# A change to a kernel

A Trainium2 kernel in Tile for eight cores. Each change is traced through the code before it is run; then its result is given, and at the end why.

## The inputs

From the reference program:

~~~python
D_MODEL = 1024
BATCH = 1
SEQ = 1024
DEPTH = 1
EPS = 1e-6
NEG_INF = -1e30
Q_BLOCK = 128
MLA_HEADS = 8
MLA_NOPE = 64
MLA_ROPE = 32
MLA_V = 64
MLA_Q_RANK = 384
MLA_KV_RANK = 256
ROPE_THETA = 10000.0
NSA_HEADS = 8
NSA_KV_HEADS = 2
NSA_REP = NSA_HEADS // NSA_KV_HEADS
NSA_DH = 64
L_CMP = 32
D_CMP = 16
CMP_HID = 128
L_SEL = 64
N_SEL = 16
W_WIN = 512
D_MIX = MLA_HEADS * MLA_V + NSA_HEADS * NSA_DH
NSA_KV = NSA_KV_HEADS * NSA_DH
D_IN = MLA_Q_RANK + MLA_KV_RANK + MLA_ROPE + NSA_HEADS * NSA_DH + 6 * NSA_KV + 3 * NSA_HEADS
D_FF = 2816
CONV_W = 3
kernel_name = 'mla_nsa_hybrid_convffn'
_drawn_inputs = setup_float32
def setup_float32(seed: int = 0) -> dict:
    key = jax.random.key(0)
    ks = jax.random.split(key, 20)
    f32 = jnp.float32
    L = DEPTH
    def nrm(k, shape, fan_in):
        return jax.random.normal(k, shape, f32) * (fan_in ** -0.5)
    def gain(k, shape):
        return 1.0 + 0.01 * jax.random.normal(k, shape, f32)
    return {
        'x': jax.random.normal(ks[0], (BATCH, SEQ, D_MODEL), f32),
        'attn_norm': gain(ks[1], (L, D_MODEL)),
        'w_in': nrm(ks[2], (L, D_MODEL, D_IN), D_MODEL),
        'q_norm': gain(ks[3], (L, MLA_Q_RANK)),
        'kv_norm': gain(ks[4], (L, MLA_KV_RANK)),
        'w_uq': nrm(ks[5], (L, MLA_Q_RANK, MLA_HEADS * (MLA_NOPE + MLA_ROPE)), MLA_Q_RANK),
        'w_ukv': nrm(ks[6], (L, MLA_KV_RANK, MLA_HEADS * (MLA_NOPE + MLA_V)), MLA_KV_RANK),
        'cmp_pos_k': 0.1 * jax.random.normal(ks[7], (L, L_CMP, NSA_DH), f32),
        'cmp_pos_v': 0.1 * jax.random.normal(ks[8], (L, L_CMP, NSA_DH), f32),
        'cmp_k_w1': nrm(ks[9], (L, L_CMP, NSA_DH, CMP_HID), L_CMP * NSA_DH),
        'cmp_k_w2': nrm(ks[10], (L, CMP_HID, NSA_DH), CMP_HID),
        'cmp_v_w1': nrm(ks[11], (L, L_CMP, NSA_DH, CMP_HID), L_CMP * NSA_DH),
        'cmp_v_w2': nrm(ks[12], (L, CMP_HID, NSA_DH), CMP_HID),
        'w_o': nrm(ks[13], (L, D_MIX, D_MODEL), D_MIX),
        'ffn_norm': gain(ks[14], (L, D_MODEL)),
        'w_up': nrm(ks[15], (L, D_MODEL, 2 * D_FF), D_MODEL),
        'conv_w': nrm(ks[16], (L, CONV_W, 2 * D_FF), CONV_W),
        'conv_b': 0.01 * jax.random.normal(ks[17], (L, 2 * D_FF), f32),
        'w_down': nrm(ks[18], (L, D_FF, D_MODEL), D_FF),
        'final_norm': gain(ks[19], (D_MODEL,)),
    }
def setup_float32(seed=0):
    import zlib
    import numpy as np
    out = dict(_drawn_inputs(seed))
    spreads = {}
    factors = {'attn_norm': 8.0,
     'q_norm': 8.0,
     'kv_norm': 8.0,
     'cmp_pos_k': 8.0,
     'ffn_norm': 32.247,
     'conv_b': 32.195,
     'final_norm': 32.258,
     'cmp_pos_v': 8.0}
    for name, (base, spread) in spreads.items():
        noise = np.random.default_rng([zlib.crc32(name.encode()), seed]).standard_normal(out[name].shape)
        drawn = base * np.exp(spread * noise) if base else spread * noise
        out[name] = jnp.asarray(drawn.astype(out[name].dtype))
    for name, factor in factors.items():
        out[name] = (out[name] * factor).astype(out[name].dtype)
    return out
def setup_inputs():
    return {k: jnp.asarray(v).astype(jnp.bfloat16) for k, v in setup_float32(0).items()}
~~~

## The kernel

This version passes the check below. Parts that the changes do not touch are left out, as marked.

~~~python
from contextlib import ExitStack
import numpy as np
import ml_dtypes
import concourse.bass as bass
from concourse import mybir
BF = mybir.dt.bfloat16
F32 = mybir.dt.float32
F16 = mybir.dt.float16
AX = mybir.AxisListType
OP = mybir.AluOpType
AF = mybir.ActivationFunctionType
bf16 = ml_dtypes.bfloat16
MS = 256.0
S = 1024
D = 1024
NT = 8
DIN = 1976
H = 8
NCMP = 63
EPS = 1e-6
NEG = -1e30
NFF = 22
NA = 14
G8 = [list(range(8))]
C_CQ, C_CKV, C_KR, C_QN = 0, 384, 640, 672
C_KC, C_VC, C_KS, C_VS, C_KW, C_VW, C_GT = 1184, 1312, 1440, 1568, 1696, 1824, 1952
def input_shard_spec():
    return {}
def _tables():
# ... lines 30 to 45 left out
    cc = np.tile(np.concatenate([c, c], 0), (4, 1))
    ss = np.tile(np.concatenate([-s, s], 0), (4, 1))
    t["rope"] = np.concatenate(
        [cc.reshape(128, 8, 128).transpose(1, 0, 2), ss.reshape(128, 8, 128).transpose(1, 0, 2)],
        axis=2,
# ... lines 51 to 77 left out
def kernel(tc, ins, outs):
    nc = tc.nc
    ET = mybir.EngineType
    with tc.manual_schedule(engines={ET.PE, ET.Activation, ET.DVE, ET.SP}):
        _body(tc, nc, ins, outs)
def _body(tc, nc, ins, outs):
# ... lines 84 to 89 left out
    w_up = ins["w_up"][0].rearrange("(k p) c -> p k c", p=128)
    w_dn = ins["w_down"][0].rearrange("(k p) c -> p k c", p=128)
    w_o = ins["w_o"][0]
    pid = nc.sync.partition_id()
    V, SC, GP = nc.vector, nc.scalar, nc.gpsimd
    sd, ad = nc.sync.dma_start, nc.scalar.dma_start
    def mm(o, l, r, start, stop):
        nc.tensor.matmul(o, l, r, start=start, stop=stop, skip_group_check=True)
    def act(o, i, f, **kw):
        SC.activation(o, i, f, **kw)
    def row(a):
        return ins[a][0].rearrange("(a b) -> a b", b=128)
    with ExitStack() as es:
        P = es.enter_context(tc.tile_pool(name="P", bufs=1))
        gA = P.tile([128, 112], F32, name="gA")
# ... lines 105 to 109 left out
        cst = P.tile([128, 128 * 5 + 504 + 8], BF, name="cst")
# ... lines 111 to 113 left out
        id16 = P.tile([128, 128], F16, name="id16")
        x_sb = P.tile([128, D], BF, name="x_sb")
        xh = P.tile([2, D], BF, name="xh")
        selh = P.tile([2, 2], BF, name="selh")
        gB = P.tile([128, 88], F32, name="gB")
        gfin = P.tile([128, D], BF, name="gfin")
        WO = P.tile([128, 8, D], BF, name="WO")
        WUa = P.tile([128, 8, 2, NA * 128], BF, name="WUa")
        R3 = P.tile([128, 8, 130], BF, name="R3")
        S3 = P.tile([128, 8, 130], BF, name="S3")
        As = ExitStack()
        A = As.enter_context(tc.tile_pool(name="A", bufs=1, side="right"))
        R1 = A.tile([128, 8, 322], F16, name="R1")
        R2a = A.tile([128, 8, 384], F16, name="R2a")
        R2b = A.tile([128, 8, 264], BF, name="R2b")
        W1 = A.tile([128, 32, 128], BF, name="W1")
        w2k = A.tile([128, 64], BF, name="w2k")
        w2v = A.tile([128, 64], BF, name="w2v")
        posT = A.tile([128, 32], BF, name="posT")
        kcmp = A.tile([128, 64], F16, name="kcmp")
        vcmp = A.tile([64, 66], BF, name="vcmp")
        O = A.tile([128, 8, 128], BF, name="O")
        hb = A.tile([128, 2], F32, name="hb")
        AW = As.enter_context(tc.tile_pool(name="AW", bufs=2, side="right"))
        P1s = ExitStack()
        P1 = P1s.enter_context(tc.tile_pool(name="P1", bufs=1))
        WI = P1.tile([128, 8, DIN], BF, name="WI")
        WQ = P1.tile([128, 3, 768], BF, name="WQ")
        WQN = P1.tile([128, 3, 8, 64], BF, name="WQN")
        WQR = P1.tile([128, 3, 8, 32], BF, name="WQR")
        WKN = P1.tile([128, 2, 8, 64], BF, name="WKN")
        WQS = P1.tile([128, 3, 8, 32], BF, name="WQS")
        WKRS = P1.tile([128, 8, 32], BF, name="WKRS")
        WKV = P1.tile([128, 2, 1024], BF, name="WKV")
        S1 = P1.tile([128, 8, 322], F16, name="S1")
        S2a = P1.tile([64, 8, 384], F16, name="S2a")
        S2b = P1.tile([128, 8, 264], BF, name="S2b")
        rope = P1.tile([128, 256], F32, name="rope")
        graw1 = P1.tile([128, 128], BF, name="graw1")
        graw2 = P1.tile([128, 128], BF, name="graw2")
        praw = P1.tile([32, 2, 64], BF, name="praw")
        xn = P1.tile([128, D], F16, name="xn")
        nT = P1.tile([128, 8, 128], F16, name="nT")
        wz = P1.tile([128, 512], BF, name="wz")
        V.memset(wz[:], 0.0)
        sd(out=x_sb[:], in_=x[bass.ds(pid * 128, 128), :])
# ... lines 160 to 163 left out
        sd(out=cst[:, 0:256], in_=tb["cst"][:, 0:256])
        sd(out=graw1[16:19], in_=row("q_norm"))
        sd(out=graw1[19:21], in_=row("kv_norm"))
        sd(out=rope[:], in_=tb["rope"][bass.ds(pid, 1), :, :].rearrange("a p c -> (a p) c"))
        sd(out=WQ[:], in_=w_uq)
        sd(out=WKV[:], in_=w_ukv)
        sd(out=graw1[8:16], in_=row("ffn_norm"))
        sd(out=graw1[21:65], in_=row("conv_b"))
        cw = ins["conv_w"][0].rearrange("w (a b) -> w a b", b=128)
        sd(out=graw1[65:109], in_=cw[2])
        sd(out=graw2[0:44], in_=cw[0])
        sd(out=graw2[44:88], in_=cw[1])
# ... lines 176 to 182 left out
        sd(out=cst[:, 256:], in_=tb["cst"][:, 256:])
        sd(out=R2a[64:69, :, 0:128], in_=tb["qaug"][bass.ds(pid, 1), :, :].rearrange("a r (s f) -> (a r) s f", f=128))
        sd(out=R2a[64:69, :, 128:256], in_=tb["kaug"][:, :].rearrange("r (s f) -> r s f", f=128))
        sd(out=R2a[64:69, :, 256:384], in_=tb["kaugw"][:, :].rearrange("r (s f) -> r s f", f=128))
        sd(out=kcmp[64:69, :], in_=tb["caug"][:, :])
        sd(out=w2k[:], in_=ins["cmp_k_w2"][0])
        sd(out=w2v[:], in_=ins["cmp_v_w2"][0])
        sd(out=praw[:, 0, :], in_=ins["cmp_pos_k"][0])
        sd(out=praw[:, 1, :], in_=ins["cmp_pos_v"][0])
        s0 = (pid * 128 + 1022) % 1024
        sd(out=xh[:], in_=x[bass.ds(s0, 2), :])
        sd(out=selh[:], in_=tb["selh"][bass.ds(pid, 1), :, :].rearrange("a p c -> (a p) c"))
        PS1s = ExitStack()
        PS = PS1s.enter_context(tc.psum_pool(name="PS", bufs=1))
        PB = PS1s.enter_context(tc.psum_pool(name="PB", bufs=5))
        def warm(n):
            pw = PB.tile([128, 512], F32, name="pw", tag="pw", bufs=1)
            for _ in range(n):
                mm(pw[:], wz[:, 0:128], wz[:], True, True)
        warm(8)
        junk = S1[:].rearrange("p a b -> p (a b)")[:, 0:D]
        ssx = P1.tile([128, 1], F32, name="ssx")
        rsx = P1.tile([128, 1], F32, name="rsx")
        pg0 = PB.tile([128, 8], F32, name="pg0", tag="b")
        mm(pg0[:], graw1[0:8, :], id16[0:8, 0:8], True, True)
        V.tensor_copy(gA[:, 0:8], pg0[:])
        act(junk, x_sb[:], AF.Square, accum_out=ssx[:])
        act(rsx[:], ssx[:], AF.Ln, scale=1.0 / D, bias=epst)
        act(rsx[:], rsx[:], AF.Exp, scale=-0.5)
        warm(4)
        for a in range(2):
            V.tensor_scalar(xn[:, a * 512 : a * 512 + 512], x_sb[:, a * 512 : a * 512 + 512], rsx[:], None, OP.mult)
        kr3 = WI[:, :, 640:672].rearrange("p k (a b) -> p k a b", a=2)
        ws3 = WKRS[:].rearrange("p k (a b) -> p k a b", a=2)
        ptx = [PB.tile([128, 4, 128], F16, name="ptx%d" % a, tag="b") for a in range(2)]
        for k in range(8):
            nc.tensor.transpose(ptx[k // 4][:, k % 4, :], xn[:, k * 128 : k * 128 + 128], id16[:])
        V.tensor_tensor(nT[:, 0:4, :], ptx[0][:], gA[:, 0:4].unsqueeze(2).to_broadcast([128, 4, 128]), OP.mult)
        for k in range(4, 8):
            act(nT[:, k, :], ptx[1][:, k - 4, :], AF.Copy, scale=gA[:, k : k + 1])
        GP.tensor_copy(ws3[:, :, 0, :], kr3[:, :, 1, :])
        GP.tensor_copy(ws3[:, :, 1, :], kr3[:, :, 0, :])
        GP.memset(S1[96:128, :, 0:128], 0.0)
        GP.memset(S1[96:128, :, 128:256], MS)
        GP.memset(S1[:, :, 320:322], 1.0)
        z1 = PS.tile([128, 8, 128], F32, name="z1", tag="a")
        for c in range(5):
            for k in range(8):
                mm(z1[:, c, :], WI[:, k, c * 128 : c * 128 + 128], nT[:, k, :], k == 0, k == 7)
        for k in range(8):
            mm(z1[0:32, 5, :], WI[:, k, 640:672], nT[:, k, :], k == 0, k == 7)
# ... lines 234 to 237 left out
        for k in range(3):
            V.tensor_copy(WQN[:, k, :, :], qr4[:, k, :, 0:64])
            GP.tensor_copy(WQR[:, k, :, :], qr4[:, k, :, 64:96])
            GP.tensor_copy(WQS[:, k, :, 0:16], qr4[:, k, :, 80:96])
            GP.tensor_copy(WQS[:, k, :, 16:32], qr4[:, k, :, 64:80])
        pg = PB.tile([128, 512], BF, name="pg", tag="b")
        nc.tensor.transpose(pg[:, 0:109], graw1[0:109, :], ident[0:109, 0:109])
        nc.tensor.transpose(pg[:, 128:216], graw2[0:88, :], ident[0:88, 0:88])
        sq = P1.tile([128, 5, 128], BF, name="sq")
        act(sq[:, 0:3, :], z1[:, 0:3, :], AF.Square, scale=384.0 ** -0.5)
        act(sq[:, 3:5, :], z1[:, 3:5, :], AF.Square, scale=256.0 ** -0.5)
        V.tensor_copy(gA[:, 8:109], pg[:, 8:109])
        pr = PB.tile([128, 2, 128], F32, name="pr", tag="b")
        for c in range(3):
            mm(pr[:, 0, :], ones, sq[:, c, :], c == 0, c == 2)
        for c in range(2):
            mm(pr[:, 1, :], ones, sq[:, 3 + c, :], c == 0, c == 1)
        rq = P1.tile([128, 2, 128], F32, name="rq")
        act(rq[:], pr[:], AF.Ln, bias=epst)
        act(rq[:], rq[:], AF.Exp, scale=-0.5)
        t1 = P1.tile([128, 2, 128], F32, name="t1")
        cosb, sinb = rope[:, 0:128], rope[:, 128:256]
        krb = P1.tile([32, 1, 128], F16, name="krb")
# ... lines 261 to 266 left out
        cn = P1.tile([128, 5, 128], F16, name="cn")
        for c in range(5):
            V.scalar_tensor_tensor(cn[:, c, :], z1[:, c, :], gA[:, 16 + c : 17 + c], rq[:, c // 3, :], OP.mult, OP.mult)
        pqr = PB.tile([128, 4, 128], F32, name="pqr", tag="b")
        for t in range(2):
            for k in range(3):
                mm(pqr[:, t, :], WQR[:, k, 4 * t : 4 * t + 4, :].rearrange("p a b -> p (a b)"), cn[:, k, :], k == 0, k == 2)
            for k in range(3):
                mm(pqr[:, 2 + t, :], WQS[:, k, 4 * t : 4 * t + 4, :].rearrange("p a b -> p (a b)"), cn[:, k, :], k == 0, k == 2)
        pq = PB.tile([128, 4, 128], F32, name="pq", tag="b")
        for t in range(4):
            for k in range(3):
                mm(pq[:, t, :], WQN[:, k, 2 * t : 2 * t + 2, :].rearrange("p a b -> p (a b)"), cn[:, k, :], k == 0, k == 2)
        pk = PB.tile([128, 4, 128], F32, name="pk", tag="b")
        for t in range(4):
            for k in range(2):
                mm(pk[:, t, :], WKN[:, k, 2 * t : 2 * t + 2, :].rearrange("p a b -> p (a b)"), cn[:, 3 + k, :], k == 0, k == 1)
        pv = PB.tile([128, 8, 64], F32, name="pv", tag="b")
        for k in range(2):
            mm(pv[:], cn[:, 3 + k, :], kv4[:, k, :, 64:128], k == 0, k == 1)
        t2 = P1.tile([128, 4, 128], F32, name="t2")
        V.tensor_tensor(t2[:, 0:2, :], pqr[:, 0:2, :], cosb.unsqueeze(1).to_broadcast([128, 2, 128]), OP.mult)
        V.tensor_tensor(t2[:, 2:4, :], pqr[:, 2:4, :], sinb.unsqueeze(1).to_broadcast([128, 2, 128]), OP.mult)
        S1r = S1[64:96, :, 0:128].rearrange("p (t e) f -> p t e f", e=4)
# ... lines 291 to 294 left out
        for j in range(4):
            eng = GP if j < 2 else V
            eng.tensor_tensor(S1r[:, :, j, :], t2[32 * j : 32 * j + 32, 0:2, :], t2[32 * j : 32 * j + 32, 2:4, :], OP.add)
        SC.copy(S1k[:, :, 0, :], pk[0:64])
        V.tensor_copy(S1k[:, :, 1, :], pk[64:128])
        SC.copy(S1[:, :, 256:320], pv[:])
        with tc.collective(replica_groups=G8, shared_outs=[R1[:]], sems=1) as cc:
            inc = cc.remote_dma_broadcast_einops(R1[:], S1[:], remote_sem=cc.sems[0], rearrange="R p S f -> S p R f")
            cc.wait_inc(cc.sems[0], inc, acquire=[R1[:]])
        V.tensor_copy(W1[0:1, 0, 0:1], S1[0:1, 7, 319:320])
        V.tensor_copy(W1[64:65, 0, 0:1], S1[0:1, 7, 319:320])
        sd(out=W1[0:64], in_=ins["cmp_k_w1"][0].rearrange("l d e -> d l e"))
        sd(out=W1[64:128], in_=ins["cmp_v_w1"][0].rearrange("l d e -> d l e"))
        GP.memset(S2b[:, :, 192:193], 1.0)
        GP.memset(S2b[:, :, 257:258], 1.0)
        GP.memset(S2b[:, :, 261:264], 0.0)
        nq = PB.tile([128, 4, 128], F32, name="nq", tag="b")
        for t in range(4):
            for k in range(8):
                mm(nq[:, t, :], WI[:, k, C_QN + t * 128 : C_QN + t * 128 + 128], nT[:, k, :], k == 0, k == 7)
        S2q = S2a[:, :, 0:128].rearrange("p (t e) f -> p t e f", e=2)
        nk = PB.tile([128, 4, 128], F32, name="nk", tag="b")
        for i, c in enumerate((C_KC, C_VC, C_KS, C_KW)):
            for k in range(8):
                mm(nk[:, i, :], WI[:, k, c : c + 128], nT[:, k, :], k == 0, k == 7)
        nv = PB.tile([128, 512], F32, name="nv", tag="b")
        for k in range(8):
            mm(nv[:, 0:128], nT[:, k, :], WI[:, k, C_VS : C_VS + 128], k == 0, k == 7)
        for k in range(8):
            mm(nv[:, 128:280], nT[:, k, :], WI[:, k, C_VW : C_VW + 152], k == 0, k == 7)
        SC.copy(S2q[:, :, 0, :], nq[0:64])
        V.tensor_copy(S2q[:, :, 1, :], nq[64:128])
        V.tensor_copy(gB[:], pg[:, 128:216])
        cp = [SC.copy, V.tensor_copy]
        for g in range(2):
            r = slice(64 * g, 64 * g + 64)
            cp[g](S2b[0:64, 4 * g, 0:128], nk[r, 0, :])
            cp[g](S2b[64:128, 4 * g, 0:128], nk[r, 1, :])
        for g in range(2):
            r = slice(64 * g, 64 * g + 64)
            cp[g](S2a[:, 4 * g, 128:384].rearrange("p (a b) -> p a b", a=2), nk[r, 2:4, :])
            V.tensor_copy(
                S2a[:, 4 * g + 1 : 4 * g + 4, 128:384], S2a[:, 4 * g : 4 * g + 1, 128:384].to_broadcast([64, 3, 256])
            )
        for g in range(2):
# ... lines 340 to 343 left out
            V.tensor_copy(
                S2b[:, 4 * g + 1 : 4 * g + 4, 0:258], S2b[:, 4 * g : 4 * g + 1, 0:258].to_broadcast([128, 3, 258])
            )
        SC.copy(S2b[:, :, 258:261], nv[:, 256:280].rearrange("p (h c) -> p h c", c=3))
        with tc.collective(replica_groups=G8, shared_outs=[R2a[:], R2b[:]], sems=1) as cc:
            inc = cc.remote_dma_broadcast_einops(R2a[0:64], S2a[:], remote_sem=cc.sems[0], rearrange="R p S f -> S p R f")
            inc += cc.remote_dma_broadcast_einops(R2b[:], S2b[:], remote_sem=cc.sems[0], rearrange="R p S f -> S p R f")
            cc.wait_inc(cc.sems[0], inc, acquire=[R2a[:], R2b[:]])
        V.tensor_copy(WO[0:1, 0, 0:1], S2b[0:1, 0, 258:259])
        V.tensor_copy(WO[64:65, 0, 0:1], S2b[64:65, 0, 258:259])
        sd(out=WO[0:64], in_=w_o[0:512, :].rearrange("(h p) c -> p h c", p=64))
        sd(out=WO[64:128], in_=w_o[512:1024, :].rearrange("(h p) c -> p h c", p=64))
        sd(out=gfin[:], in_=ins["final_norm"][:].unsqueeze(0).to_broadcast([128, D]))
        pgp = PB.tile([128, 32], BF, name="pgp", tag="b")
        nc.tensor.transpose(pgp[:], praw[:].rearrange("p a b -> p (a b)"), ident[0:32, 0:32])
        V.tensor_copy(posT[:], pgp[:])
        PS1s.close()
        P1s.close()
        PD = es.enter_context(tc.tile_pool(name="PD", bufs=1, reuse_waits="tile"))
        WD = PD.tile([128, NFF, D], BF, name="WD")
        WUb = PD.tile([128, 8, 2, (NFF - NA) * 128], BF, name="WUb")
        def up_piece(c, b, gate=None):
            t, base = (WUa, 0) if c < NA else (WUb, NA)
            o = b * 2816 + c * 128
            dst = t[:, :, b, (c - base) * 128 : (c - base + 2) * 128]
            if gate is not None:
                GP.tensor_copy(dst[0:1, 0, 0:1], gate)
            sd(out=dst, in_=w_up[:, :, o : o + 256])
        def dn_piece(c, n, gate=None):
            if gate is not None:
                GP.tensor_copy(WD[0:1, c, 0:1], gate)
            sd(out=WD[:, c : c + n, :], in_=w_dn[:, c : c + n, :])
        pieces = []
        for c in range(0, 10, 2):
            pieces += [lambda g, c=c: up_piece(c, 0, g), lambda g, c=c: up_piece(c, 1, g)]
        PAs = ExitStack()
        PX = PAs.enter_context(tc.psum_pool(name="PX", bufs=2))
        PY = PAs.enter_context(tc.psum_pool(name="PY", bufs=2))
        PZ = PAs.enter_context(tc.psum_pool(name="PZ", bufs=2))
        gat = A.tile([128, 8, 3], F32, name="gat")
        osum = A.tile([128, 8, 64], F32, name="osum")
        class Br:
            pass
        def mk(tag, q, k, v, mrow, scale, win, norm):
            b = Br()
            b.q, b.k, b.v, b.mrow, b.scale, b.win, b.norm = q, k, v, mrow, scale, win, norm
            b.nm = A.tile([128, 8], BF, name="nm" + tag)
            return b
        def p1_step(b, qt):
            lo = max(0, qt - 4) if b.win else 0
            ps = PX.tile([128, 1024], F32, name="ps", tag="ps")
            for c0 in range(lo, qt + 1, 4):
                c1 = min(c0 + 4, qt + 1)
                o0, o1 = (c0 - lo) * 128, (c1 - lo) * 128
                last = c1 == qt + 1
                lowm = b.win and qt >= 4 and c0 == lo
                mm(ps[:, o0:o1], b.q(qt, qt + 1), b.k(c0, c1), True, not (last or lowm))
                if lowm:
                    mm(ps[:, 0:128], ident, maskw, False, not last)
                if last:
                    mm(ps[:, o1 - 128 : o1], ident, mask1, False, True)
            n = (qt + 1 - lo) * 128
            V.tensor_reduce(b.nm[:, qt : qt + 1], ps[:, 0:n], axis=AX.X, op=OP.max)
            return 0.07 + n / 960.0
        def pm_step(b, g):
            pm = PY.tile([128, 512], F32, name="pm", tag="st")
            for qt in range(4 * g, 4 * g + 4):
                mm(pm[0:1, (qt % 4) * 128 : (qt % 4) * 128 + 128], b.nm[:, qt : qt + 1], nident, True, True)
            SC.copy(b.mrow(g), pm[0:1, :].rearrange("p (a f) -> p a f", a=4))
            return 0.55
        pend = []
        def flush(n):
            while len(pend) > n:
                pend.pop(0)()
        def p2_step(b, g, kt):
            if kt == 0:
                b.acc = PZ.tile([128, 4, 65], F32, name="acc", tag="acc")
            q0 = max(kt, 4 * g)
            q1 = min(kt + 5, 4 * g + 4) if b.win else 4 * g + 4
            st = PY.tile([128, 512], F32, name="st", tag="st")
            n = (q1 - q0) * 128
            diag = kt >= 4 * g
            wlow = b.win and 4 * g <= kt + 4 < 4 * g + 4
            mm(st[:, 0:n], b.k(kt, kt + 1), b.q(q0, q1), True, not (diag or wlow))
            if diag:
                mm(st[:, 0:128], mask1, ident, False, not wlow)
            if wlow:
                mm(st[:, n - 128 : n], maskw, ident, False, True)
            pt = AW.tile([128, 512], BF, name="pt", tag="pt", bufs=4)
            act(pt[:, 0:n], st[:, 0:n], AF.Exp, scale=b.scale)
            acc = b.acc
            def pv():
                for qt in range(q0, q1):
                    mm(acc[:, qt % 4, :], pt[:, (qt - q0) * 128 : (qt - q0) * 128 + 128], b.v(kt),
                       kt == 0 and qt == q0, kt == qt)
                if kt == 4 * g + 3:
                    b.norm(acc, g)
            pend.append(pv)
            flush(2)
            return 0.1 + n / 1200.0
        def bc(r):
            return r.unsqueeze(2).to_broadcast([128, 4, 64])
        def norm_mla(acc, g):
            rec = AW.tile([128, 4], F32, name="rec", tag="rec")
            V.reciprocal(rec[:], acc[:, :, 64])
            V.tensor_tensor(O[:, 4 * g : 4 * g + 4, 0:64], acc[:, :, 0:64], bc(rec[:]), OP.mult)
        def norm_nsa(gi, final):
            def f(acc, g):
                gs = slice(4 * g, 4 * g + 4)
                rec = AW.tile([128, 4], F32, name="rec", tag="rec")
                V.reciprocal(rec[:], acc[:, :, 64])
                V.tensor_tensor(rec[:], rec[:], gat[:, gs, gi], OP.mult)
                if final:
                    for qt in range(4 * g, 4 * g + 4):
                        V.scalar_tensor_tensor(
                            O[:, qt, 64:128], acc[:, qt % 4, 0:64], rec[:, qt % 4 : qt % 4 + 1], osum[:, qt, :],
                            OP.mult, OP.add,
                        )
                    transposes(g)
                else:
                    tmp = AW.tile([128, 4, 64], F32, name="tmp", tag="tmp")
                    V.tensor_tensor(tmp[:], acc[:, :, 0:64], bc(rec[:]), OP.mult)
                    GP.tensor_tensor(osum[:, gs, :], tmp[:], osum[:, gs, :], OP.add)
            return f
        def transposes(g):
            po = PY.tile([128, 4, 128], BF, name="po", tag="st")
            for qt in range(4):
                nc.tensor.transpose(po[:, qt, :], O[:, 4 * g + qt, :], ident)
            V.tensor_copy(S3[:, 4 * g : 4 * g + 2, 2:130], po[:, 0:2, :])
            SC.copy(S3[:, 4 * g + 2 : 4 * g + 4, 2:130], po[:, 2:4, :])
            n = 4 if g == 0 else 3
            V.tensor_copy(S3[:, 4 * g + 1 : 4 * g + 1 + n, 0:2], po[:, 0:n, 126:128])
        GP.memset(S3[:, 0:1, 0:2], 0.0)
        def comp_a():
            ph = PX.tile([128, 1024], F32, name="ph", tag="ps")
            for l in range(32):
                mm(ph[:, 66:67], W1[0:64, l, :], posT[0:64, l : l + 1], l == 0, l == 31)
                mm(ph[:, 578:579], W1[64:128, l, :], posT[64:128, l : l + 1], l == 0, l == 31)
            V.tensor_copy(hb[:], ph[:].rearrange("p (a b) -> p a b", a=2)[:, :, 66])
            ph = PX.tile([128, 1024], F32, name="ph", tag="ps")
            kcv = R2b[:, :, 0:128].rearrange("p s (n l) -> p s n l", l=16)
            for l in range(32):
                for b in range(2):
                    o = 512 * b + (1 if l < 16 else 0)
                    r = slice(64 * b, 64 * b + 64)
                    mm(ph[:, o : o + 64], W1[r, l, :], kcv[r, :, :, l % 16], l == 0, l == 31)
            hu = A.tile([128, 2, 63], F32, name="hu")
            for b in range(2):
                V.tensor_scalar(hu[:, b, :], ph[:, 512 * b + 1 : 512 * b + 64], hb[:, b : b + 1], None, OP.add)
            ha = A.tile([128, 2, 63], F32, name="ha")
            GP.tensor_tensor(ha[:], hu[:], hu[:], OP.mult)
            GP.tensor_scalar(ha[:], ha[:], 0.044715, 1.0, OP.mult, OP.add)
            GP.tensor_tensor(ha[:], ha[:], hu[:], OP.mult)
            GP.tensor_scalar(ha[:], ha[:], -26.0, None, OP.max)
            GP.tensor_scalar(gat[:], R2b[:, :, 258:261], -42.0, None, OP.max)
            comp_a.h = (hu, ha)
            return 0.5
        def comp_b():
            hu, ha = comp_a.h
            act(gat[:], gat[:], AF.Exp, scale=-1.0)
            act(gat[:], gat[:], AF.Ln, bias=onef)
            act(gat[:], gat[:], AF.Exp, scale=-1.0)
            act(ha[:], ha[:], AF.Exp, scale=-2.0 * float(np.sqrt(2.0 / np.pi)))
            act(ha[:], ha[:], AF.Ln, bias=onef)
            act(ha[:], ha[:], AF.Exp, scale=-1.0)
            hg = A.tile([128, 2, 63], BF, name="hg")
            GP.tensor_tensor(hg[:], ha[:], hu[:], OP.mult)
            comp_a.hg = hg
            return 1.0
        def comp_c():
            hg = comp_a.hg
            pc = PY.tile([128, 512], F32, name="pc", tag="st")
            mm(pc[0:64, 0:63], w2k[:], hg[:, 0, :], True, True)
            mm(pc[0:63, 128:192], hg[:, 1, :], w2v[:], True, True)
            V.tensor_copy(kcmp[0:64, 0:63], pc[0:64, 0:63])
            GP.memset(vcmp[:, 64:66], 1.0)
            V.tensor_copy(vcmp[0:63, 0:64], pc[0:63, 128:192])
            return 0.3
        def comp_d():
            psc = PX.tile([128, 1024], F32, name="psc", tag="ps")
# ... lines 524 to 526 left out
            cm = A.tile([128, 8], F32, name="cm")
            cpr = A.tile([128, 8, 63], BF, name="cpr")
# ... lines 529 to 534 left out
        def comp_e():
            cpr = comp_a.cpr
            ptc = PY.tile([64, 8, 128], BF, name="ptc", tag="st")
            for qt in range(8):
                nc.tensor.transpose(ptc[0:63, qt, :], cpr[:, qt, :], ident)
            pcT = A.tile([64, 8, 128], BF, name="pcT")
            SC.copy(pcT[0:63], ptc[0:63])
            comp_a.pcT = pcT
            return 1.0
        def comp_f():
            pcT = comp_a.pcT
            for g in range(2):
                gs = slice(4 * g, 4 * g + 4)
                acc = PZ.tile([128, 4, 65], F32, name="accc", tag="acc")
                for qt in range(4 * g, 4 * g + 4):
                    mm(acc[:, qt % 4, :], pcT[0:63, qt, :], vcmp[0:63, 0:65], True, True)
                rec = AW.tile([128, 4], F32, name="rec", tag="rec")
                V.reciprocal(rec[:], acc[:, :, 64])
                V.tensor_tensor(rec[:], rec[:], gat[:, gs, 0], OP.mult)
                V.tensor_tensor(rec[:], rec[:], valid[:, gs], OP.mult)
                V.tensor_tensor(osum[:, gs, :], acc[:, :, 0:64], bc(rec[:]), OP.mult)
            return 0.0
        bm = mk("m", lambda a, b: R1[0:97, a:b, 0:128], lambda a, b: R1[0:97, a:b, 128:256],
                lambda k: R1[:, k, 256:321], lambda g: R1[96:97, 4 * g : 4 * g + 4, 0:128],
                96.0 ** -0.5, False, norm_mla)
        bs = mk("s", lambda a, b: R2a[0:69, a:b, 0:128], lambda a, b: R2a[0:69, a:b, 128:256],
                lambda k: R2b[:, k, 128:193], lambda g: R2a[64:65, 4 * g : 4 * g + 4, 0:128],
                0.125, False, norm_nsa(1, False))
        bw = mk("w", lambda a, b: R2a[0:97, a:b, 0:128], lambda a, b: R2a[0:97, a:b, 256:384],
                lambda k: R2b[:, k, 193:258], lambda g: R2a[96:97, 4 * g : 4 * g + 4, 0:128],
                0.125, True, norm_nsa(2, True))
        s1 = []
        for bi, b in enumerate((bm, bs, bw)):
            for qt in range(8):
# ... lines 569 to 571 left out
                if qt == 4:
                    s1.append(("pm", b, 0))
        s1.append(("pm", bw, 1))
        s2 = []
        for b in (bm, bs, bw):
            for g in range(2):
                s2 += [("p2", b, g, kt) for kt in range(4 * g + 4)]
            if b is bm:
                s2 += [("f", f) for f in (comp_a, comp_b, comp_c, comp_d, comp_e)]
        i = next(i for i, u in enumerate(s2) if u[0] == "p2" and u[1] is bs)
        s2.insert(i + 2, ("f", comp_f))
        done = set()
        t1_, t2_ = 0.0, 0.0
        npc = 0
        while s1 or s2:
            nxt = s2[0] if s2 else None
            ready = nxt is not None and (nxt[0] != "p2" or (id(nxt[1]), nxt[2]) in done)
            if s1 and (not ready or t1_ <= t2_):
                u = s1.pop(0)
                if u[0] == "p1":
                    t1_ += p1_step(u[1], u[2])
                    if pieces and u[2] >= 3:
                        pieces.pop(0)(u[1].nm[0:1, u[2] : u[2] + 1])
                else:
                    t2_ = max(t2_, t1_) + pm_step(u[1], u[2])
                    done.add((id(u[1]), u[2]))
            else:
                s2.pop(0)
                t2_ += nxt[1]() if nxt[0] == "f" else p2_step(*nxt[1:])
        flush(0)
        for p in pieces:
            p(bw.nm[0:1, 7:8])
        with tc.collective(replica_groups=G8, shared_outs=[R3[:]], sems=1) as cc:
            inc = cc.remote_dma_broadcast_einops(R3[:], S3[:], remote_sem=cc.sems[0], rearrange="R p S f -> S p R f")
            cc.wait_inc(cc.sems[0], inc, acquire=[R3[:]])
        for c in range(10, NFF, 2):
            gate = S3[0:1, 7, 129:130] if c == 10 else None
            up_piece(c, 0, gate)
            up_piece(c, 1)
            if c == 10:
# ... lines 612 to 617 left out
        dn = PD2.tile([128, 2, 512], F32, name="dn")
        F = es.enter_context(tc.tile_pool(name="F", bufs=1, side="right"))
        FW = es.enter_context(tc.tile_pool(name="FW", bufs=3, side="right"))
        PU = es.enter_context(tc.psum_pool(name="PU", bufs=3))
        hn = F.tile([128, 8, 130], BF, name="hn")
        h16 = F.tile([128, 8, 128], F16, name="h16")
        hsq = F.tile([128, 9, 130], BF, name="hsq")
        rs = F.tile([128, 1, 130], F32, name="rs")
        PH = es.enter_context(tc.psum_pool(name="PH", bufs=1))
        hT = [PH.tile([128, 512], F32, name="hT%d" % b) for b in range(3)]
        def hv(m, a=0, b=130):
            return hT[m // 3][:, (m % 3) * 130 + a : (m % 3) * 130 + b]
# ... lines 630 to 645 left out
        def up(j):
            pu = PU.tile([128, 2, 130], F32, name="pu", tag="pu")
            wu, jw = (WUa, j) if j < NA else (WUb, j - NA)
            for b in range(2):
                for k in range(8):
                    mm(pu[:, b, :], wu[:, k, b, jw * 128 : jw * 128 + 128], hn[:, k, :], k == 0, k == 7)
            return pu
        def conv(j, pu):
            us = FW.tile([128, 2, 130], F32, name="us", tag="us")
            V.tensor_tensor(us[:], pu[:], rs[:].to_broadcast([128, 2, 130]), OP.mult)
            cv = FW.tile([128, 2, 128], F32, name="cv", tag="cv")
# ... lines 657 to 663 left out
            sg = FW.tile([128, 128], F32, name="sg", tag="sg")
            act(sg[:], cv[:, 0, :], AF.Silu)
            at = FW.tile([128, 128], BF, name="at", tag="at", bufs=4)
            GP.tensor_tensor(at[:], sg[:], cv[:, 1, :], OP.mult)
            return at
        def down(j, at):
            for n in range(2):
                mm(dn[:, n, :], at[:], WD[:, j, n * 512 : n * 512 + 512], False, j == NFF - 1)
        LAG = 2
        ats = {}
        for j in range(NFF):
            pu = up(j)
            if j == 0:
                prs = PU.tile([128, 130], F32, name="prs", tag="pu")
# ... lines 678 to 688 left out
        of = F.tile([128, D], BF, name="of")
        jk = F.tile([128, 2, 512], BF, name="jk")
        fs = F.tile([128, 4], F32, name="fs")
# ... lines 692 to 695 left out
        G = F.tile([128, 8, D], BF, name="G")
# ... lines 697 to 699 left out
        sd(out=out.rearrange("(r p) f -> p r f", p=128), in_=G[:])
~~~

## The check

Each version is built for the chip and then run in the instruction-level simulator with its race detector on. The run must end, and the outputs must be finite and agree with the reference within bounds. A version can fail by a data race, a semaphore race, a deadlock, NaN or inf, wrong values, a read of memory that it has not written, or a refusal by the build. The simulator fills memory that was never written with NaN and refuses most reads of bytes that still belong to an earlier tile. Tile gives a tile its slot at its first write; tiles of one tag take their slots in the order in which the code first writes them, while other ready work may be reordered; a deadlock over slots is found when the kernel is built.

## Change 1, to the kernel above

~~~diff
--- before.py
+++ after.py
@@ -97,6 +97,13 @@
         nc.tensor.matmul(o, l, r, start=start, stop=stop, skip_group_check=True)
     def act(o, i, f, **kw):
         SC.activation(o, i, f, **kw)
+    def after(d, r):
+        tc.add_manual_dep(
+            d.ins, r.ins.name,
+            mybir.DependencyInfo(mybir.DependencyClass.Sync, mybir.DependencyReason.DATA),
+            reason="load paced by compute",
+        )
+        return d
     def row(a):
         return ins[a][0].rearrange("(a b) -> a b", b=128)
     with ExitStack() as es:
@@ -192,18 +199,19 @@
         s0 = (pid * 128 + 1022) % 1024
         sd(out=xh[:], in_=x[bass.ds(s0, 2), :])
         sd(out=selh[:], in_=tb["selh"][bass.ds(pid, 1), :, :].rearrange("a p c -> (a p) c"))
-        PS1s = ExitStack()
-        PS = PS1s.enter_context(tc.psum_pool(name="PS", bufs=1))
-        PB = PS1s.enter_context(tc.psum_pool(name="PB", bufs=5))
+        PAs = ExitStack()
+        PX = PAs.enter_context(tc.psum_pool(name="PX", bufs=2))
+        PY = PAs.enter_context(tc.psum_pool(name="PY", bufs=2))
+        PZ = PAs.enter_context(tc.psum_pool(name="PZ", bufs=2))
         def warm(n):
-            pw = PB.tile([128, 512], F32, name="pw", tag="pw", bufs=1)
+            pw = PZ.tile([128, 512], F32, name="pw", tag="acc")
             for _ in range(n):
                 mm(pw[:], wz[:, 0:128], wz[:], True, True)
         warm(8)
         junk = S1[:].rearrange("p a b -> p (a b)")[:, 0:D]
         ssx = P1.tile([128, 1], F32, name="ssx")
         rsx = P1.tile([128, 1], F32, name="rsx")
-        pg0 = PB.tile([128, 8], F32, name="pg0", tag="b")
+        pg0 = PZ.tile([128, 8], F32, name="pg0", tag="acc")
         mm(pg0[:], graw1[0:8, :], id16[0:8, 0:8], True, True)
         V.tensor_copy(gA[:, 0:8], pg0[:])
         act(junk, x_sb[:], AF.Square, accum_out=ssx[:])
@@ -214,7 +222,7 @@
             V.tensor_scalar(xn[:, a * 512 : a * 512 + 512], x_sb[:, a * 512 : a * 512 + 512], rsx[:], None, OP.mult)
         kr3 = WI[:, :, 640:672].rearrange("p k (a b) -> p k a b", a=2)
         ws3 = WKRS[:].rearrange("p k (a b) -> p k a b", a=2)
-        ptx = [PB.tile([128, 4, 128], F16, name="ptx%d" % a, tag="b") for a in range(2)]
+        ptx = [PY.tile([128, 4, 128], F16, name="ptx%d" % a, tag="st") for a in range(2)]
         for k in range(8):
             nc.tensor.transpose(ptx[k // 4][:, k % 4, :], xn[:, k * 128 : k * 128 + 128], id16[:])
         V.tensor_tensor(nT[:, 0:4, :], ptx[0][:], gA[:, 0:4].unsqueeze(2).to_broadcast([128, 4, 128]), OP.mult)
@@ -225,7 +233,7 @@
         GP.memset(S1[96:128, :, 0:128], 0.0)
         GP.memset(S1[96:128, :, 128:256], MS)
         GP.memset(S1[:, :, 320:322], 1.0)
-        z1 = PS.tile([128, 8, 128], F32, name="z1", tag="a")
+        z1 = PX.tile([128, 8, 128], F32, name="z1", tag="ps")
         for c in range(5):
             for k in range(8):
                 mm(z1[:, c, :], WI[:, k, c * 128 : c * 128 + 128], nT[:, k, :], k == 0, k == 7)
@@ -240,14 +248,14 @@
             GP.tensor_copy(WQR[:, k, :, :], qr4[:, k, :, 64:96])
             GP.tensor_copy(WQS[:, k, :, 0:16], qr4[:, k, :, 80:96])
             GP.tensor_copy(WQS[:, k, :, 16:32], qr4[:, k, :, 64:80])
-        pg = PB.tile([128, 512], BF, name="pg", tag="b")
+        pg = PZ.tile([128, 512], BF, name="pg", tag="acc")
         nc.tensor.transpose(pg[:, 0:109], graw1[0:109, :], ident[0:109, 0:109])
         nc.tensor.transpose(pg[:, 128:216], graw2[0:88, :], ident[0:88, 0:88])
         sq = P1.tile([128, 5, 128], BF, name="sq")
         act(sq[:, 0:3, :], z1[:, 0:3, :], AF.Square, scale=384.0 ** -0.5)
         act(sq[:, 3:5, :], z1[:, 3:5, :], AF.Square, scale=256.0 ** -0.5)
         V.tensor_copy(gA[:, 8:109], pg[:, 8:109])
-        pr = PB.tile([128, 2, 128], F32, name="pr", tag="b")
+        pr = PZ.tile([128, 2, 128], F32, name="pr", tag="acc")
         for c in range(3):
             mm(pr[:, 0, :], ones, sq[:, c, :], c == 0, c == 2)
         for c in range(2):
@@ -267,21 +275,21 @@
         cn = P1.tile([128, 5, 128], F16, name="cn")
         for c in range(5):
             V.scalar_tensor_tensor(cn[:, c, :], z1[:, c, :], gA[:, 16 + c : 17 + c], rq[:, c // 3, :], OP.mult, OP.mult)
-        pqr = PB.tile([128, 4, 128], F32, name="pqr", tag="b")
+        pqq = PX.tile([128, 2, 4, 128], F32, name="pqq", tag="ps")
+        pqr, pq = pqq[:, 0], pqq[:, 1]
         for t in range(2):
             for k in range(3):
                 mm(pqr[:, t, :], WQR[:, k, 4 * t : 4 * t + 4, :].rearrange("p a b -> p (a b)"), cn[:, k, :], k == 0, k == 2)
             for k in range(3):
                 mm(pqr[:, 2 + t, :], WQS[:, k, 4 * t : 4 * t + 4, :].rearrange("p a b -> p (a b)"), cn[:, k, :], k == 0, k == 2)
-        pq = PB.tile([128, 4, 128], F32, name="pq", tag="b")
         for t in range(4):
             for k in range(3):
                 mm(pq[:, t, :], WQN[:, k, 2 * t : 2 * t + 2, :].rearrange("p a b -> p (a b)"), cn[:, k, :], k == 0, k == 2)
-        pk = PB.tile([128, 4, 128], F32, name="pk", tag="b")
+        pk = PY.tile([128, 4, 128], F32, name="pk", tag="st")
         for t in range(4):
             for k in range(2):
                 mm(pk[:, t, :], WKN[:, k, 2 * t : 2 * t + 2, :].rearrange("p a b -> p (a b)"), cn[:, 3 + k, :], k == 0, k == 1)
-        pv = PB.tile([128, 8, 64], F32, name="pv", tag="b")
+        pv = PY.tile([128, 8, 64], F32, name="pv", tag="st")
         for k in range(2):
             mm(pv[:], cn[:, 3 + k, :], kv4[:, k, :, 64:128], k == 0, k == 1)
         t2 = P1.tile([128, 4, 128], F32, name="t2")
@@ -297,27 +305,25 @@
             eng.tensor_tensor(S1r[:, :, j, :], t2[32 * j : 32 * j + 32, 0:2, :], t2[32 * j : 32 * j + 32, 2:4, :], OP.add)
         SC.copy(S1k[:, :, 0, :], pk[0:64])
         V.tensor_copy(S1k[:, :, 1, :], pk[64:128])
-        SC.copy(S1[:, :, 256:320], pv[:])
+        s1done = SC.copy(S1[:, :, 256:320], pv[:])
         with tc.collective(replica_groups=G8, shared_outs=[R1[:]], sems=1) as cc:
             inc = cc.remote_dma_broadcast_einops(R1[:], S1[:], remote_sem=cc.sems[0], rearrange="R p S f -> S p R f")
             cc.wait_inc(cc.sems[0], inc, acquire=[R1[:]])
-        V.tensor_copy(W1[0:1, 0, 0:1], S1[0:1, 7, 319:320])
-        V.tensor_copy(W1[64:65, 0, 0:1], S1[0:1, 7, 319:320])
-        sd(out=W1[0:64], in_=ins["cmp_k_w1"][0].rearrange("l d e -> d l e"))
+        after(sd(out=W1[0:64], in_=ins["cmp_k_w1"][0].rearrange("l d e -> d l e")), s1done)
         sd(out=W1[64:128], in_=ins["cmp_v_w1"][0].rearrange("l d e -> d l e"))
         GP.memset(S2b[:, :, 192:193], 1.0)
         GP.memset(S2b[:, :, 257:258], 1.0)
         GP.memset(S2b[:, :, 261:264], 0.0)
-        nq = PB.tile([128, 4, 128], F32, name="nq", tag="b")
+        nqk = PX.tile([128, 2, 4, 128], F32, name="nqk", tag="ps")
+        nq, nk = nqk[:, 0], nqk[:, 1]
         for t in range(4):
             for k in range(8):
                 mm(nq[:, t, :], WI[:, k, C_QN + t * 128 : C_QN + t * 128 + 128], nT[:, k, :], k == 0, k == 7)
         S2q = S2a[:, :, 0:128].rearrange("p (t e) f -> p t e f", e=2)
-        nk = PB.tile([128, 4, 128], F32, name="nk", tag="b")
         for i, c in enumerate((C_KC, C_VC, C_KS, C_KW)):
             for k in range(8):
                 mm(nk[:, i, :], WI[:, k, c : c + 128], nT[:, k, :], k == 0, k == 7)
-        nv = PB.tile([128, 512], F32, name="nv", tag="b")
+        nv = PZ.tile([128, 512], F32, name="nv", tag="acc")
         for k in range(8):
             mm(nv[:, 0:128], nT[:, k, :], WI[:, k, C_VS : C_VS + 128], k == 0, k == 7)
         for k in range(8):
@@ -333,7 +339,7 @@
         for g in range(2):
             r = slice(64 * g, 64 * g + 64)
             cp[g](S2a[:, 4 * g, 128:384].rearrange("p (a b) -> p a b", a=2), nk[r, 2:4, :])
-            V.tensor_copy(
+            GP.tensor_copy(
                 S2a[:, 4 * g + 1 : 4 * g + 4, 128:384], S2a[:, 4 * g : 4 * g + 1, 128:384].to_broadcast([64, 3, 256])
             )
         for g in range(2):
@@ -344,20 +350,17 @@
             V.tensor_copy(
                 S2b[:, 4 * g + 1 : 4 * g + 4, 0:258], S2b[:, 4 * g : 4 * g + 1, 0:258].to_broadcast([128, 3, 258])
             )
-        SC.copy(S2b[:, :, 258:261], nv[:, 256:280].rearrange("p (h c) -> p h c", c=3))
+        s2done = SC.copy(S2b[:, :, 258:261], nv[:, 256:280].rearrange("p (h c) -> p h c", c=3))
         with tc.collective(replica_groups=G8, shared_outs=[R2a[:], R2b[:]], sems=1) as cc:
             inc = cc.remote_dma_broadcast_einops(R2a[0:64], S2a[:], remote_sem=cc.sems[0], rearrange="R p S f -> S p R f")
             inc += cc.remote_dma_broadcast_einops(R2b[:], S2b[:], remote_sem=cc.sems[0], rearrange="R p S f -> S p R f")
             cc.wait_inc(cc.sems[0], inc, acquire=[R2a[:], R2b[:]])
-        V.tensor_copy(WO[0:1, 0, 0:1], S2b[0:1, 0, 258:259])
-        V.tensor_copy(WO[64:65, 0, 0:1], S2b[64:65, 0, 258:259])
-        sd(out=WO[0:64], in_=w_o[0:512, :].rearrange("(h p) c -> p h c", p=64))
+        after(sd(out=WO[0:64], in_=w_o[0:512, :].rearrange("(h p) c -> p h c", p=64)), s2done)
         sd(out=WO[64:128], in_=w_o[512:1024, :].rearrange("(h p) c -> p h c", p=64))
         sd(out=gfin[:], in_=ins["final_norm"][:].unsqueeze(0).to_broadcast([128, D]))
-        pgp = PB.tile([128, 32], BF, name="pgp", tag="b")
+        pgp = PZ.tile([128, 32], BF, name="pgp", tag="acc")
         nc.tensor.transpose(pgp[:], praw[:].rearrange("p a b -> p (a b)"), ident[0:32, 0:32])
         V.tensor_copy(posT[:], pgp[:])
-        PS1s.close()
         P1s.close()
         PD = es.enter_context(tc.tile_pool(name="PD", bufs=1, reuse_waits="tile"))
         WD = PD.tile([128, NFF, D], BF, name="WD")
@@ -366,20 +369,14 @@
             t, base = (WUa, 0) if c < NA else (WUb, NA)
             o = b * 2816 + c * 128
             dst = t[:, :, b, (c - base) * 128 : (c - base + 2) * 128]
+            d = sd(out=dst, in_=w_up[:, :, o : o + 256])
             if gate is not None:
-                GP.tensor_copy(dst[0:1, 0, 0:1], gate)
-            sd(out=dst, in_=w_up[:, :, o : o + 256])
-        def dn_piece(c, n, gate=None):
-            if gate is not None:
-                GP.tensor_copy(WD[0:1, c, 0:1], gate)
+                after(d, gate)
+        def dn_piece(c, n):
             sd(out=WD[:, c : c + n, :], in_=w_dn[:, c : c + n, :])
         pieces = []
         for c in range(0, 10, 2):
             pieces += [lambda g, c=c: up_piece(c, 0, g), lambda g, c=c: up_piece(c, 1, g)]
-        PAs = ExitStack()
-        PX = PAs.enter_context(tc.psum_pool(name="PX", bufs=2))
-        PY = PAs.enter_context(tc.psum_pool(name="PY", bufs=2))
-        PZ = PAs.enter_context(tc.psum_pool(name="PZ", bufs=2))
         gat = A.tile([128, 8, 3], F32, name="gat")
         osum = A.tile([128, 8, 64], F32, name="osum")
         class Br:
@@ -403,7 +400,7 @@
                 if last:
                     mm(ps[:, o1 - 128 : o1], ident, mask1, False, True)
             n = (qt + 1 - lo) * 128
-            V.tensor_reduce(b.nm[:, qt : qt + 1], ps[:, 0:n], axis=AX.X, op=OP.max)
+            b.red = V.tensor_reduce(b.nm[:, qt : qt + 1], ps[:, 0:n], axis=AX.X, op=OP.max)
             return 0.07 + n / 960.0
         def pm_step(b, g):
             pm = PY.tile([128, 512], F32, name="pm", tag="st")
@@ -461,10 +458,9 @@
                         )
                     transposes(g)
                 else:
-                    tmp = AW.tile([128, 4, 64], F32, name="tmp", tag="tmp")
-                    V.tensor_tensor(tmp[:], acc[:, :, 0:64], bc(rec[:]), OP.mult)
-                    GP.tensor_tensor(osum[:, gs, :], tmp[:], osum[:, gs, :], OP.add)
+                    V.tensor_tensor(osum[:, gs, :], acc[:, :, 0:64], bc(rec[:]), OP.mult)
             return f
+        s3ops = [None]
         def transposes(g):
             po = PY.tile([128, 4, 128], BF, name="po", tag="st")
             for qt in range(4):
@@ -472,14 +468,16 @@
             V.tensor_copy(S3[:, 4 * g : 4 * g + 2, 2:130], po[:, 0:2, :])
             SC.copy(S3[:, 4 * g + 2 : 4 * g + 4, 2:130], po[:, 2:4, :])
             n = 4 if g == 0 else 3
-            V.tensor_copy(S3[:, 4 * g + 1 : 4 * g + 1 + n, 0:2], po[:, 0:n, 126:128])
+            s3ops[0] = V.tensor_copy(S3[:, 4 * g + 1 : 4 * g + 1 + n, 0:2], po[:, 0:n, 126:128])
         GP.memset(S3[:, 0:1, 0:2], 0.0)
-        def comp_a():
+        def comp_0():
             ph = PX.tile([128, 1024], F32, name="ph", tag="ps")
             for l in range(32):
                 mm(ph[:, 66:67], W1[0:64, l, :], posT[0:64, l : l + 1], l == 0, l == 31)
                 mm(ph[:, 578:579], W1[64:128, l, :], posT[64:128, l : l + 1], l == 0, l == 31)
             V.tensor_copy(hb[:], ph[:].rearrange("p (a b) -> p a b", a=2)[:, :, 66])
+            return 0.0
+        def comp_a():
             ph = PX.tile([128, 1024], F32, name="ph", tag="ps")
             kcv = R2b[:, :, 0:128].rearrange("p s (n l) -> p s n l", l=16)
             for l in range(32):
@@ -495,21 +493,22 @@
             GP.tensor_scalar(ha[:], ha[:], 0.044715, 1.0, OP.mult, OP.add)
             GP.tensor_tensor(ha[:], ha[:], hu[:], OP.mult)
             GP.tensor_scalar(ha[:], ha[:], -26.0, None, OP.max)
-            GP.tensor_scalar(gat[:], R2b[:, :, 258:261], -42.0, None, OP.max)
             comp_a.h = (hu, ha)
-            return 0.5
-        def comp_b():
-            hu, ha = comp_a.h
+            return 0.0
+        def gates():
             act(gat[:], gat[:], AF.Exp, scale=-1.0)
             act(gat[:], gat[:], AF.Ln, bias=onef)
             act(gat[:], gat[:], AF.Exp, scale=-1.0)
+            return 0.4
+        def comp_b():
+            hu, ha = comp_a.h
             act(ha[:], ha[:], AF.Exp, scale=-2.0 * float(np.sqrt(2.0 / np.pi)))
             act(ha[:], ha[:], AF.Ln, bias=onef)
             act(ha[:], ha[:], AF.Exp, scale=-1.0)
             hg = A.tile([128, 2, 63], BF, name="hg")
             GP.tensor_tensor(hg[:], ha[:], hu[:], OP.mult)
             comp_a.hg = hg
-            return 1.0
+            return 0.6
         def comp_c():
             hg = comp_a.hg
             pc = PY.tile([128, 512], F32, name="pc", tag="st")
@@ -552,15 +551,17 @@
                 V.reciprocal(rec[:], acc[:, :, 64])
                 V.tensor_tensor(rec[:], rec[:], gat[:, gs, 0], OP.mult)
                 V.tensor_tensor(rec[:], rec[:], valid[:, gs], OP.mult)
-                V.tensor_tensor(osum[:, gs, :], acc[:, :, 0:64], bc(rec[:]), OP.mult)
+                tmp = AW.tile([128, 4, 64], F32, name="tmp", tag="tmp")
+                V.tensor_tensor(tmp[:], acc[:, :, 0:64], bc(rec[:]), OP.mult)
+                GP.tensor_tensor(osum[:, gs, :], tmp[:], osum[:, gs, :], OP.add)
             return 0.0
-        bm = mk("m", lambda a, b: R1[0:97, a:b, 0:128], lambda a, b: R1[0:97, a:b, 128:256],
+        bm = mk("m", lambda a, b: R1[:, a:b, 0:128], lambda a, b: R1[:, a:b, 128:256],
                 lambda k: R1[:, k, 256:321], lambda g: R1[96:97, 4 * g : 4 * g + 4, 0:128],
                 96.0 ** -0.5, False, norm_mla)
-        bs = mk("s", lambda a, b: R2a[0:69, a:b, 0:128], lambda a, b: R2a[0:69, a:b, 128:256],
+        bs = mk("s", lambda a, b: R2a[:, a:b, 0:128], lambda a, b: R2a[:, a:b, 128:256],
                 lambda k: R2b[:, k, 128:193], lambda g: R2a[64:65, 4 * g : 4 * g + 4, 0:128],
                 0.125, False, norm_nsa(1, False))
-        bw = mk("w", lambda a, b: R2a[0:97, a:b, 0:128], lambda a, b: R2a[0:97, a:b, 256:384],
+        bw = mk("w", lambda a, b: R2a[:, a:b, 0:128], lambda a, b: R2a[:, a:b, 256:384],
                 lambda k: R2b[:, k, 193:258], lambda g: R2a[96:97, 4 * g : 4 * g + 4, 0:128],
                 0.125, True, norm_nsa(2, True))
         s1 = []
@@ -573,13 +574,16 @@
                     s1.append(("pm", b, 0))
         s1.append(("pm", bw, 1))
         s2 = []
-        for b in (bm, bs, bw):
+        extra = {
+            ("m", 1, 3): [comp_0], ("m", 1, 7): [comp_a], ("s", 0, 0): [gates], ("s", 0, 2): [comp_b],
+            ("s", 0, 3): [comp_c], ("s", 1, 1): [comp_d], ("s", 1, 4): [comp_e], ("w", 0, 2): [comp_f],
+        }
+        for b, t in ((bm, "m"), (bs, "s"), (bw, "w")):
             for g in range(2):
-                s2 += [("p2", b, g, kt) for kt in range(4 * g + 4)]
-            if b is bm:
-                s2 += [("f", f) for f in (comp_a, comp_b, comp_c, comp_d, comp_e)]
-        i = next(i for i, u in enumerate(s2) if u[0] == "p2" and u[1] is bs)
-        s2.insert(i + 2, ("f", comp_f))
+                for kt in range(4 * g + 4):
+                    s2.append(("p2", b, g, kt))
+                    s2 += [("f", f) for f in extra.get((t, g, kt), ())]
+        GP.tensor_scalar(gat[:], R2b[:, :, 258:261], -42.0, None, OP.max)
         done = set()
         t1_, t2_ = 0.0, 0.0
         npc = 0
@@ -591,7 +595,7 @@
                 if u[0] == "p1":
                     t1_ += p1_step(u[1], u[2])
                     if pieces and u[2] >= 3:
-                        pieces.pop(0)(u[1].nm[0:1, u[2] : u[2] + 1])
+                        pieces.pop(0)(u[1].red)
                 else:
                     t2_ = max(t2_, t1_) + pm_step(u[1], u[2])
                     done.add((id(u[1]), u[2]))
@@ -599,13 +603,14 @@
                 s2.pop(0)
                 t2_ += nxt[1]() if nxt[0] == "f" else p2_step(*nxt[1:])
         flush(0)
+        s3done = s3ops[0]
         for p in pieces:
-            p(bw.nm[0:1, 7:8])
+            p(bw.red)
         with tc.collective(replica_groups=G8, shared_outs=[R3[:]], sems=1) as cc:
             inc = cc.remote_dma_broadcast_einops(R3[:], S3[:], remote_sem=cc.sems[0], rearrange="R p S f -> S p R f")
             cc.wait_inc(cc.sems[0], inc, acquire=[R3[:]])
         for c in range(10, NFF, 2):
-            gate = S3[0:1, 7, 129:130] if c == 10 else None
+            gate = s3done if c == 10 else None
             up_piece(c, 0, gate)
             up_piece(c, 1)
             if c == 10:
~~~

### Trace

1. The hunks in order.
 - `after(d, r)` is new and calls `tc.add_manual_dep` with a Sync edge.
 - `PS`/`PB` give way to `PX`, `PY`, `PZ` (`bufs=2` each), opened early as `PAs`.
 - `pw`, `pg0`, `pg`, `pr`, `nv`, `pgp` move to tag `acc`; `ptx`, `pk`, `pv` to `st`; `z1` to `ps`.
 - `pqr`+`pq` become `pqq`, and `nq`+`nk` become `nqk`, both on tag `ps`.
 - The W1, WO and up-piece loads are gated by edges in place of one-element copies.
 - One S2a broadcast copy goes from DVE to GP.
 - `dn_piece` loses its gate argument.
 - `b.red`, `s3ops` and `s3done` are new.
 - `osum` is now first written by the bs norm, and comp_f adds to it.
 - comp_a is split into comp_0 and comp_a, comp_b into gates and comp_b; the gat clamp moves before the loop.
 - The q/k operands read all 128 partitions.
 - `extra` places the comp steps.

2. PSUM space. `ps` tiles: z1 is 8·128·4 = 4096 bytes, pqq 2·4·128·4 = 4096, ps 4096. That is two banks, times 2 = 4 banks. `st`: pk, pv and st are 2048 bytes, so 2 banks. `acc`: pw and nv are 2048, acc is 1040, so 2 banks. The sum is 8, exactly the eight banks the Trainium skill's PSUM page gives. In `pqq[:, 0]` and `pqq[:, 1]` each half is one bank, so each matmul output stays inside one bank.

3. Can a start flag clear another open group? The PSUM page says a first matmul clears the written-bits of its whole bank over the quadrants written. The pqr groups run one after another (k = 0..2 finishes before the next t), and pq lies in the other bank. nq and nk likewise. comp_0 interleaves columns 66 and 578, which are in banks 0 and 1 of its tile. No open group is cut.

4. Slots of `acc` in the front part, in first-write order: pw, pg0, pw, pg, pr, nv, pgp. pg lives long, since `V.tensor_copy(gB[:], pg[:, 128:216])` comes after nv's matmuls in code. Does nv wait on pg, and pg on nv? pr is finished once the `rq` Ln has read it, so nv has pr's slot. Even if nv took pg's slot, the gB copy stands on DVE behind `S2q[:, :, 1, :]`, which needs only nq, and nq precedes nv on PE. No cycle either way. pgp then takes a slot freed by gB or by nv's readers.

5. Slots of `st`: ptx0 and ptx1 are both filled, then read into nT; pk and pv follow, read by the S1 copies; then pm/st/pc/ptc. Slots of `ps`: z1, pqq, then nqk needs z1 released. z1's printed readers (sq, cn) depend only on z1, pr and gA. The first p1 tile needs pqq, read by t2 and the S1 copies. All readers come earlier in code than the next writer of that slot. The left-out lines 261 to 266 and 291 to 294 are unchanged and can name pqr, pq or z1 as before.

6. Edge direction in `after`. `add_manual_dep(d.ins, r.ins.name, ...)` takes the later instruction as the source and the earlier by name; the edge makes the load wait on compute. r is always created earlier: s1done, s2done, `b.red` (set in `p1_step` just before `pieces.pop(0)`), and `s3ops[0]`, set by `transposes` before `flush(0)` returns. Could SP stall on something it must itself feed later? s1done needs WI, WQ, WKV and rope, all issued earlier on SP. s2done needs the same, and bw.red needs the R2 collective, which the code places earlier. No cycle.

7. The removed gate copies. They wrote one element of W1, WO, WUa, or of WD when given a gate, which the load then overwrote. W1 is a fresh tile in A; WO and WUa are fresh in P. Only the first of each load pair is gated, but the other half writes disjoint partitions or columns and its readers are tracked. `dn_piece` calls are in left-out lines 612 to 617; whether one passes a gate is not visible.

8. osum order. The bs norm for g = 1 fires in the pv of kt = 7. After (s,1,7) `pend` holds s16, s17. After (w,0,0) s16 is popped; after (w,0,1) s17 is popped and its norm emitted, writing osum for 4..7. After (w,0,2) w00 is popped, then comp_f is emitted. So comp_f adds to written osum. The bw norm for g = 0 comes with w03, popped after (w,1,1), later than comp_f. The order is write, GP add, final read, each tracked.

9. `acc` slots around comp_f. w's g = 0 acc is first written by w00's pv, before comp_f; bs g = 1's acc was freed by its norm. accc for g = 0 takes the other slot; accc for g = 1 waits only for DVE reads of the first. w's g = 1 acc is first written at w10's pv, after w03's norm and comp_f. No slot cycle.

10. gat and the split comps. The clamp writes gat from R2b after the acquire; gates runs at (s,0,0), and the first bs norm is emitted after (s,0,3). comp_0 (m,1,3) precedes comp_a (m,1,7), so hb is set. comp_b, comp_c, comp_d, comp_e and comp_f stay in order, and every key exists in the loops. comp_d now runs after bs row-64 maxima exist for both halves; its operands are left out, so its use of that row is not visible.

11. GP copy of S2a. Source and destination are both SBUF, legal for GP; the DVE/ACT producers and the collective reading S2a are ordered by tracked access. `GP.tensor_tensor` in comp_f reads tmp and osum, both SBUF.

12. Full-height operands. For bm: S1 rows 96:128 hold 0 in q and MS in k, broadcast to R1. Rows 97:128 contribute 0·MS = 0, while row 96 is used as before. For R2a, S2a fills rows 0:64 and DMAs fill 64:69. bw previously read 0:97 in columns 0:128 and 256:384, so an unseen line already writes 69:97 there. Are 97:128, and 69:128 of columns 128:256, written too? No printed line does it; lines 176 to 182, just before the R2a loads, are left out. Also, q row 96 holds the bw maximum once pm runs, so bs needs k row 96 at columns 128:256 to be 0. S1's fills cover the whole 96:128 block. This point rests on unseen lines and stays open, with no visible fault.

13. Weighing. Slots, banks, edges and the osum reordering all close on printed lines. The riskiest access is `R2a[:, a:b, 128:256]` over rows 69:128. A missing fill there would appear as a read of unwritten memory. The nearest printed parallel is `GP.memset(S1[96:128, :, 128:256], MS)`, which closes R1 only. The forecast is a pass, with G the main alternative.

Verdict before the run: it passes the check (chance of passing: 77 in 100).

### Result

The version passed the check.

## Why change 1 passed

A near version read memory that it had not written, or went out of bounds:

~~~text
concourse.bass_interp.WorkerFailure: Worker process crashed during simulation: 1 (exit code 1), 2 (exit code 1), 3 (exit code 1), 4 (exit code 1), 5 (exit code 1), 6 (exit code 1), 7 (exit code 1), 8 (exit code 1)
Worker 1 raised RuntimeError: Attempt to read data for sbuf tensor osum_521 (id: 58) accessed memory that's uninitialized
(The other workers' errors are in this exception's `raised`, and on stderr.)
~~~

From that version to this one:

~~~diff
--- before.py
+++ after.py
@@ -577,5 +577,5 @@
         extra = {
             ("m", 1, 3): [comp_0], ("m", 1, 7): [comp_a], ("s", 0, 0): [gates], ("s", 0, 2): [comp_b],
-            ("s", 0, 3): [comp_c], ("s", 1, 1): [comp_d], ("s", 1, 4): [comp_e], ("s", 1, 7): [comp_f],
+            ("s", 0, 3): [comp_c], ("s", 1, 1): [comp_d], ("s", 1, 4): [comp_e], ("w", 0, 2): [comp_f],
         }
         for b, t in ((bm, "m"), (bs, "s"), (bw, "w")):
~~~

The easiest place to break is `osum`. The `bs` norm now writes it plainly, `V.tensor_tensor(osum[:, gs, :], acc[:, :, 0:64], bc(rec[:]), OP.mult)`, while `comp_f` adds: `GP.tensor_tensor(osum[:, gs, :], tmp[:], osum[:, gs, :], OP.add)`. The `bs` norms must therefore be emitted before `comp_f`.

Norms run late. `pend.append(pv)` and `flush(2)` leave two closures waiting, so after ("s", 1, 7) the list holds kt 6 and kt 7 of `bs`, group 1, and the norm sits in kt 7. The first `bw` step pops kt 6 and the second pops kt 7. The entry `("w", 0, 2): [comp_f]` comes one step after that, and before the `bw` norm for group 0, which pops after ("w", 1, 1).

The near version had `("s", 1, 7): [comp_f]`. Group 0 was written by then, but `osum` rows 4 to 7 of the middle axis were not. The message names only `osum_521` as uninitialized; the only printed read of `osum` emitted ahead of its writer there is the add of `comp_f` for g = 1. The deciding rule is how Tile finds dependencies: it tracks accesses in the order written, so a read emitted ahead of its writer has nothing to wait for. On a chip (not run) that version would add stale bytes, and the later norm would overwrite the sum, losing the compressed branch for that group.

The trace in hindsight. Step 8 decided it: it ran the `pend` list by hand and found the group 1 norm emitted at ("w", 0, 1), before `comp_f`. The recount agrees, and the near version's message confirms that this order is what matters. Step 9's `acc` slot order also recounts correctly.

No step that bears on the result is false. Step 7 is wrong in two details: the removed copies wrote two elements each of `W1` and `WO` (partitions 0 and 64), and every `up_piece` load from `pieces` is gated, not only the first of a pair. Step 13 ranked the R2a read as riskiest, although the near run shows the `osum` order to be the tight place, with one step to spare.

Step 12 rested on left-out lines. The pass settles that rows 69:128 of columns 128:256 are written by unprinted lines, and that the extra rows leave the outputs within bounds. Step 7's doubt about a `dn_piece` gate, and step 10's about the operands of `comp_d`, are settled for the build and this run.

To carry over. When a change makes a deferred closure the first writer of a buffer and another step an accumulator into it, run the deferral list by hand up to that step and check that the writer for every group has been emitted.
